# A change to a kernel

A Trainium2 kernel in raw Bass. Each change is traced through the code before it is run; then its result is given, and at the end why.

## The inputs

From the reference program:

~~~python
D_MODEL = 1024
BATCH = 1
SEQ = 512
DEPTH = 1
GRID_W = 64
CTX_LEN = 256
F_GROUPS = 4
F_GROUP_DIM = 128
F_WIDTH = F_GROUPS * F_GROUP_DIM
DN_HEADS = 8
DN_HEAD_DIM = 128
DN_WIDTH = DN_HEADS * DN_HEAD_DIM
DN_CHUNK = 64
SHORT_CONV = 5
N_DIR = 2
N_BRANCH = 2
COL_A = 0
COL_B = COL_A + N_DIR * DN_HEADS
COL_K = COL_B + N_DIR * DN_HEADS
COL_V = COL_K + DN_WIDTH
COL_Q = COL_V + DN_WIDTH
COL_Z = COL_Q + DN_WIDTH
COL_F = COL_Z + DN_WIDTH
COL_G = COL_F + F_WIDTH
IN_COLS = COL_G + N_BRANCH * D_MODEL
PEER_HEADS = 8
PEER_N_KEYS = 128
PEER_EXPERTS = PEER_N_KEYS * PEER_N_KEYS
PEER_KEY_DIM = 256
PEER_TOPK = 16
PEER_TOKEN_BLOCK = 128
N_MOD = 6
DEEPNORM_ALPHA = (2 * DEPTH) ** 0.25
DEEPNORM_BETA = (8 * DEPTH) ** -0.25
LN_EPS = 1e-6
RMS_EPS = 1e-6
L2_EPS = 1e-6
kernel_name = "hybrid_fnet_deltanet_peer_dit_layer"
_drawn_inputs = setup_inputs
def setup_inputs(seed: int = 0) -> dict:
    key = jax.random.key(seed)
    ks = jax.random.split(key, 20)
    def nrm(k, shape, s):
        return jax.random.normal(k, shape, jnp.float32) * s
    dir_shape = (DEPTH, N_DIR, DN_HEADS)
    dt = jnp.exp(jax.random.uniform(ks[9], dir_shape, jnp.float32, math.log(1e-3), math.log(1e-1)))
    return {
        'x': nrm(ks[0], (BATCH, SEQ, D_MODEL), 1.0),
        'c': nrm(ks[1], (BATCH, D_MODEL), 1.0),
        'ctx': nrm(ks[2], (BATCH, CTX_LEN, D_MODEL), 1.0),
        'c_ctx': nrm(ks[3], (D_MODEL,), 1.0),
        'w_ada': nrm(ks[4], (DEPTH, D_MODEL, N_MOD * D_MODEL), 0.5 * D_MODEL ** -0.5),
        'b_ada': nrm(ks[5], (DEPTH, N_MOD * D_MODEL), 0.02),
        'w_in': nrm(ks[6], (DEPTH, D_MODEL, IN_COLS), D_MODEL ** -0.5),
        'conv_w': nrm(ks[7], (DEPTH, SHORT_CONV, 3 * DN_WIDTH), SHORT_CONV ** -0.5),
        'a_log': jnp.log(jax.random.uniform(ks[8], dir_shape, jnp.float32, 1.0, 16.0)),
        'dt_bias': dt + jnp.log(-jnp.expm1(-dt)),
        'dn_norm_w': 1.0 + nrm(ks[10], (DEPTH, DN_HEAD_DIM), 0.02),
        'w_four': nrm(ks[11], (DEPTH, F_WIDTH, D_MODEL), F_WIDTH ** -0.5),
        'w_dn': nrm(ks[12], (DEPTH, DN_WIDTH, D_MODEL), DN_WIDTH ** -0.5),
        'w_out': nrm(ks[13], (DEPTH, D_MODEL, D_MODEL), DEEPNORM_BETA * D_MODEL ** -0.5),
        'ln_g': 1.0 + nrm(ks[14], (DEPTH, 2, D_MODEL), 0.02),
        'ln_b': nrm(ks[15], (DEPTH, 2, D_MODEL), 0.02),
        'peer_w_query': nrm(ks[16], (DEPTH, D_MODEL, PEER_HEADS * PEER_KEY_DIM), D_MODEL ** -0.5),
        'peer_sub_keys': nrm(ks[17], (DEPTH, PEER_HEADS, 2, PEER_N_KEYS, PEER_KEY_DIM // 2),
                             (PEER_KEY_DIM // 2) ** -0.5),
        'peer_u': nrm(ks[18], (DEPTH, PEER_EXPERTS, D_MODEL), D_MODEL ** -0.5),
        'peer_v': nrm(ks[19], (DEPTH, PEER_EXPERTS, D_MODEL), DEEPNORM_BETA * PEER_HEADS ** -0.5),
    }
def setup_inputs(seed=0):
    import zlib
    import numpy as np
    out = dict(_drawn_inputs(seed))
    spreads = {}
    factors = {'ctx': 8.0,
     'c_ctx': 8.0,
     'b_ada': 6.666,
     'a_log': 5.816,
     'dt_bias': 3.064,
     'dn_norm_w': 8.0}
    for name, (base, spread) in spreads.items():
        noise = np.random.default_rng([zlib.crc32(name.encode()), seed]).standard_normal(out[name].shape)
        drawn = base * np.exp(spread * noise) if base else spread * noise
        out[name] = __import__('jax').numpy.asarray(drawn.astype(out[name].dtype))
    for name, factor in factors.items():
        out[name] = (out[name] * factor).astype(out[name].dtype)
    return out
~~~

## The kernel

This version passes the check below. Parts that the changes do not touch are left out, as marked.

~~~python
import math
from contextlib import ExitStack
import numpy as np
import concourse.bass as bass
from concourse import mybir
F32 = mybir.dt.float32
F32R = mybir.dt.float32r
U32 = mybir.dt.uint32
ACT = mybir.ActivationFunctionType
ALU = mybir.AluOpType
AX = mybir.AxisListType
P = 128
D = 1024
KB = D // P
SEQ, CTX, GRID_W = 512, 256, 64
LAT = SEQ // P
CT = CTX // P
NCH = CT + LAT
H = 8
NDIR = 2
NU = NCH * NDIR
NG = NU // 4
TAPS = 5
# ... lines 24 to 29 left out
L2_EPS = 1e-6
# ... lines 31 to 35 left out
T_HEAD = 0
T_F = T_HEAD + 4 * H
T_FOUR = T_F + FG
T_MERGE = T_FOUR + 4
T_OUT = T_MERGE + 3 * KB
T_QUERY = T_OUT + KB
# ... lines 42 to 50 left out
ADA_FIRST = 2 * KB
ADA_ALL = 6 * KB
C_ID = 0
# ... lines 54 to 56 left out
C_ONE = C_LVL + LEVELS * 2 * P
# ... lines 58 to 85 left out
def bc(ap, n):
    shape = [int(s) for s in ap.shape]
    return ap.unsqueeze(len(shape)).to_broadcast([*shape, n])
# ... lines 89 to 101 left out
def layer_kernel(nc, A, dbg=None):
    stack = ExitStack()
    with stack:
# ... lines 105 to 108 left out
        bank = [stack.enter_context(nc.psum_tensor(f"bank{i}", [P, 512], F32)) for i in range(8)]
        buf = Map(nc, (nc.sbuf_base + 31) // 32 * 32, nc.sbuf_usable_end)
# ... lines 111 to 114 left out
        lat_hi = buf("lat_hi", [KB, SEQ], F32R)
        lat_lo = buf("lat_lo", [KB, SEQ], F32R)
        mods = buf("mods", [ADA_ALL, 2])
        b_ada = buf("b_ada", [ADA_ALL])
# ... lines 119 to 126 left out
        ident = cst[:, C_ID:C_ID + P]
        ones = cst[:, C_ONE:C_ONE + P]
        iota = cst[:, C_IOTA:C_IOTA + P]
        def u_dir(d):
            return cst[:, C_U + d * P:C_U + (d + 1) * P]
        def neg_dir(d):
            return cst[:, C_NEG + d * P:C_NEG + (d + 1) * P]
        after = buf.branch()
        dn = buf("dn", [H, SEQ])
        fou = buf.branch()
        ctx_hi = buf("ctx_hi", [KB, CTX], F32R)
        ctx_lo = buf("ctx_lo", [KB, CTX], F32R)
        ada = buf("ada", [2, KB * P])
        beta = buf("beta", [H * NU])
        gall = buf("gall", [H * NU])
        gcum = buf("gcum", [H * NU])
        kds = buf("kds", [H * NU])
        egl = buf("egl", [H * NU])
        cw = buf("cw", [TAPS, 3 * H])
        nrm_w = buf("nrm_w", [1])
# ... lines 147 to 153 left out
        alog = inp("alog", [16])
        expa = inp("expa", [16])
        sp = [inp(f"sp{i}", [H * NU]) for i in range(18)]
        cv = buf("cv", [2, SEQ])
# ... lines 158 to 164 stand in the diff
        rno = buf("rno", [4])
        Kn = buf("Kn", [NCH, P])
        Qn = buf("Qn", [LAT, P])
        Vt = buf("Vt", [NCH, P])
# ... lines 169 to 171 left out
        eN = buf("eN", [NU, P])
        dY = buf("dY", [NU, P])
        Lt = buf("Lt", [NU, P])
        att = buf("att", [2, NDIR, 2 * P])
        kTs = buf("kTs", [NU, P])
        qTs = buf("qTs", [2, NDIR, 2 * P])
        Kd = buf("Kd", [NU, P])
        Rd = buf("Rd", [NDIR, P])
        Vn = buf("Vn", [NDIR, P])
# ... lines 181 to 189 stand in the diff
        fourT = fou("fourT", [KB, SEQ])
        mer = fou.branch()
        fT = fou("fT", [FG, SEQ])
        fab = fou("fab", [FG, LAT, 2 * P])
        dft = fou("dft", [2, LAT, SEQ])
        low = after.branch()
        low.at += 4 * H * SEQ
# ... lines 197 to 250 left out
        split_done = sem("split_done")
        nhalf_set = sem("nhalf_set")
        cond_done = sem("cond_done")
        ada_mm = sem("ada_mm")
        mods_done = sem("mods_done")
# ... lines 256 to 269 left out
        gate_done = sem("gate_done")
        proj = sem("proj")
        conv_tap = sem("conv_tap")
        conv = sem("conv")
        silu = sem("silu")
        z_done = sem("z_done")
        sq_done = sem("sq_done")
        ssq = sem("ssq")
        rr_done = sem("rr_done")
        rn_done = sem("rn_done")
        tr = sem("tr")
        kn = sem("kn")
        trb = sem("trb")
        knt = sem("knt")
        vev = sem("vev")
        gst_done = sem("gst_done")
        gbc = sem("gbc")
        egc = sem("egc")
        dm = sem("dm")
        edm = sem("edm")
        kd_done = sem("kd_done")
# ... lines 291 to 295 left out
        nn = sem("nn")
# ... lines 297 to 304 left out
        state = sem("state")
        o_done = sem("o_done")
        sqo = sem("sqo")
# ... lines 308 to 312 left out
        rbc_done = sem("rbc_done")
        on_done = sem("on_done")
        dn_done = sem("dn_done")
# ... lines 316 to 371 left out
        def units(t):
            return t[:, :, :].rearrange("p (g d c) n -> p g d c n", g=NG, d=NDIR)
        def unit(d, chunk):
            return (chunk // 2) * 4 + d * 2 + chunk % 2
        def walk(d):
# ... lines 377 to 382 stand in the diff
            return nc.tensor.matmul(out, lo, rh, start=False, stop=stop)
        def w_block(slot, k):
            c = slice(k * P, (k + 1) * P)
            return w_hi[:, slot, c], w_lo[:, slot, c]
        block = stack.enter_context(nc.Block())
        @block.sync
        def _(sp_):
            def load_w(n, slot):
                sp_.dma_start(raw[:, slot, :], A["w"][n]).then_inc(raw_full[slot], 16)
            def load_ada(m, slot):
                sp_.dma_start(ada[:, slot, :], A["w_ada"][m]).then_inc(ada_full[slot], 16)
            sp_.dma_start(cond[:, :, :], A["cond"]).then_inc(ld_cond, 16)
            sp_.dma_start(b_ada[:, :], A["b_ada"]).then_inc(ld_cond, 16)
            load_ada(0, 0)
            load_ada(1, 1)
            for t in range(NCH):
                src = A["ctx"][t * P:(t + 1) * P, :] if t < CT else A["x"][(t - CT) * P:(t - CT + 1) * P, :]
                sp_.dma_start(xin[:, t, :], src).then_inc(ld_x[t], 16)
            sp_.dma_start(cst[:, :], A["cst"]).then_inc(ld_cst, 16)
            sp_.dma_start(ab_w[:, :, :], A["ab_w"]).then_inc(ld_ab, 16)
            sp_.dma_start(dtb[:, :], A["dtb"].partition_broadcast(P)).then_inc(ld_ab, 16)
            sp_.dma_start(alog[:, :], A["alog"].partition_broadcast(P)).then_inc(ld_ab, 16)
            sp_.dma_start(cw[:, :, :], A["cw"]).then_inc(ld_head, 16)
            sp_.dma_start(nrm_w[:, :], A["nrm_w"]).then_inc(ld_head, 16)
            load_w(0, 0)
            load_w(1, 1)
            with sp_.Fori(1, ADA_FIRST // 2) as i:
# ... lines 410 to 419 stand in the diff
                sp_.wait_ge(split_done, i + (n + 1))
                load_w(i + (n + 2), n % 2)
# ... lines 422 to 428 stand in the diff
                next_w(0, T_QUERY + j)
            with sp_.Fori(1, PH) as i:
                for j in range(4):
                    next_w(i * 4, T_QUERY + j)
# ... lines 433 to 442 left out
            def load_gl(q, slot):
                sp_.dma_start(gl[:, slot, :, :], gu_dram.rearrange("(q i) p t -> q p i t", i=4)[q]).then_inc(gl_full[slot], 16)
# ... lines 445 to 450 left out
            for j in range(2):
                sp_.wait_ge(gu_st[j], PK // 2 * 16)
# ... lines 453 to 484 left out
        def _(act):
            def hi(n, i, m, slot):
                act.wait_ge(raw_full[slot % RAW], (i * m[0] + m[1]) * 16)
                nc.scalar.copy(w_hi[:, slot, :], raw[:, slot % RAW, :]).then_inc(hi_done, 1)
            act.wait_ge(ld_cond, 32)
            nc.scalar.activation(cond_s[:, :, :], cond[:, :, :], ACT.Silu).then_inc(cond_done, 1)
            act.wait_ge(ld_ab, 48)
            nc.scalar.copy(ab_hi[:, :, :], ab_w[:, :, :]).then_inc(ab_split, 1)
            nc.scalar.activation(expa[:, :], alog[:, :], ACT.Exp).then_inc(gate_act, 1)
            act.wait_ge(mods_done, 2)
            for k in range(KB):
# ... lines 496 to 498 left out
                for s, (src, n0, n1_) in enumerate(((bank[k % 2][:, :], CTX, CTX + SEQ),
                                                    (bank[2 + k % 2][:, 0:CTX], 0, CTX))):
                    nc.scalar.activation(hm[:, k % 2, n0:n1_], src, ACT.Identity, bias=mods[:, k, s:s + 1],
                                         scale=mods[:, KB + k, s:s + 1]).then_inc(hin_mod, 1)
                act.wait_ge(hin_mod, 2 * k + 2)
                nc.scalar.copy(lat_hi[:, k, :], hm[:, k % 2, CTX:]).then_inc(hin_hi, 1)
                nc.scalar.copy(ctx_hi[:, k, :], hm[:, k % 2, 0:CTX]).then_inc(hin_hi, 1)
            for j in range(RING):
                hi(j, 0, (0, j // 2 + 1), j)
            act.wait_ge(gate_step, 5)
            nc.scalar.activation(sp[3][:, :], sp[2][:, :], ACT.Exp).then_inc(gate_act, 1)
            nc.scalar.activation(sp[4][:, :], sp[1][:, :], ACT.Exp, scale=-1.0).then_inc(gate_act, 1)
            act.wait_ge(gate_done, 4)
# ... lines 512 to 518 stand in the diff
                    nc.scalar.activation(dst[:, a:b], cv[:, o % 2, 0:b - a], ACT.Silu).then_inc(silu, 1)
# ... lines 520 to 553 stand in the diff
            act.wait_ge(dn_done, H)
            act.dma_start(dft[:, :, :, :], A["dft"]).then_inc(ld_dft, 16)
            for m in range(FG):
                act.wait_ge(f_mm, m + 1)
                nc.scalar.copy(fT[:, m, :], bank[m % 2][:, :]).then_inc(f_ev, 1)
                hi_n(T_F + RING + m)
            for m in range(FG):
                act.wait_ge(fy_mm, m + 1)
                nc.scalar.copy(fy_hi[:, m, :], bank[6 + m % 2][:, :]).then_inc(fy_h, 1)
            for m in range(H):
                nc.scalar.copy(dn_hi[:, m, :], dn[:, m, :]).then_inc(dnh, 1)
            for m in range(KB):
                act.wait_ge(four_mm, m + 1)
                nc.scalar.copy(fourT[:, m, :], bank[m % 2][:, :]).then_inc(four_ev, 1)
                if m % 2:
                    hi_n(T_FOUR + RING + m // 2)
            act.wait_ge(dnl, H)
            act.dma_start(x1[:, :, :], A["x"].rearrange("(b p) n -> p b n", p=P)).then_inc(ld_res, 16)
            with act.Fori(0, 2) as i:
                for m in range(4):
# ... lines 574 to 579 left out
                    nc.scalar.copy(mg_hi[:, bass.ds(i * 4 + m, 1), :], ma[:, 2:3, :]).then_inc(mgh, 1)
# ... lines 581 to 584 left out
            for m in range(KB):
                act.wait_ge(out_mm, m + 1)
                nc.scalar.activation(yT[:, m, :], bank[m % 2][:, :], ACT.Copy,
                                     scale=mods[:, 2 * KB + m, 0:1]).then_inc(yt_done, 1)
                hi_n(T_OUT + RING + m)
            for k in range(KB):
# ... lines 591 to 593 left out
                nc.scalar.activation(h2[:, k % 2, :], bank[k % 2][:, :], ACT.Identity, bias=mods[:, 3 * KB + k, 0:1],
                                     scale=mods[:, 4 * KB + k, 0:1]).then_inc(h2_mod, 1)
# ... lines 596 to 642 left out
            def act_c(i, y):
                act.wait_ge(cf_done, i + (y + 1))
                nc.scalar.copy(c_hi[:, y % 4, :], cf[:, y % 2, :]).then_inc(ch, 1)
# ... lines 646 to 657 left out
            for k in range(KB):
                nc.scalar.activation(acc[:, k, :], bank[k][:, :], ACT.Copy, scale=mods[:, 5 * KB + k, 0:1]).then_inc(fin, 1)
        @block.gpsimd
        def _(pool):
            def lo(slot, *count):
                pool.wait_ge(hi_done, *count)
                nc.gpsimd.tensor_sub(w_lo[:, slot, :], raw[:, slot % RAW, :],
                                     w_hi[:, slot, :].bitcast(F32)).then_inc(split_done, 1)
            nc.gpsimd.memset(nhalf[:, :], -0.5).then_inc(nhalf_set, 1)
            pool.wait_ge(nhalf_set, 1)
            pool.wait_ge(ln_var, 1)
# ... lines 669 to 689 stand in the diff
                k4 = kTs[:, :, :].rearrange("p (g d c) n -> p g d (c n)", g=NG, d=NDIR)
                for d in range(NDIR):
                    nc.gpsimd.tensor_mul(k4[:, :, d, :], knT[:, :].rearrange("p (g n) -> p g n", g=NG),
                                         e4[:, :, d, :]).then_inc(kts, 1)
                pool.wait_ge(knt, h * 3 + 3)
# ... lines 695 to 704 stand in the diff
            for n_norm in (1, 2):
                pool.wait_ge(ln_var, n_norm + 1)
                nc.gpsimd.tensor_tensor(rstd[:, 0:LAT], vare[:, 0:LAT], nhalf[:, 0:LAT], ALU.pow).then_inc(ln_rstd, 1)
            with pool.Fori(0, (T_ALL - T_QUERY - RING) // 4) as i:
                for j in range(4):
                    lo(j, i * 4 + (T_QUERY + RING + 1 + j))
# ... lines 711 to 713 left out
        def _(dve):
# ... lines 715 to 727 left out
            nc.vector.tensor_scalar(vare[:, :], mv[:, :, 1], LN_EPS, None, ALU.add).then_inc(ln_var, 1)
# ... lines 729 to 775 left out
            for d in range(NDIR):
                nc.vector.tensor_tensor(gv(gall)[:, d], gv(sp[14])[:, d], over_units(expa, d),
                                        ALU.mult).then_inc(gate_done, 1)
            link(nc.vector.tensor_scalar(sp[15][:, :], sp[4][:, :], 1.0, None, ALU.add))
            nc.vector.reciprocal(beta[:, :], sp[15][:, :]).then_inc(gate_done, 1)
            dve.wait_ge(cum_mm, 3)
            link(nc.vector.tensor_copy(gcum[:, :], bank[5][:, 0:H * NU]))
            nc.vector.tensor_tensor(sp[17][:, :], bank[5][:, H * NU:2 * H * NU], gcum[:, :],
                                    ALU.subtract).then_inc(gate_done, 1)
# ... lines 785 to 824 stand in the diff
                    dve.wait_ge(egc, h * 3 + (g + 1))
                    for q in range(4):
                        u = 4 * g + q
                        nc.vector.scalar_tensor_tensor(dY[:, u, :], bank[5 + g][:, q * P:(q + 1) * P],
                                                       gcum[:, bass.ds(h * NU + u, 1)], neg_dir(q // 2),
                                                       ALU.subtract, ALU.min).then_inc(dm, 1)
                dve.wait_ge(kk, h * 2 + 1)
                for g in range(NG):
                    dve.wait_ge(edm, h * 3 + (g + 1))
                    for q in range(4):
                        u, c = 4 * g + q, 2 * g + q % 2
                        nc.vector.scalar_tensor_tensor(Lt[:, u, :], bank[2 + c // 4][:, (c % 4) * P:(c % 4 + 1) * P],
                                                       beta[:, bass.ds(h * NU + u, 1)], dY[:, u, :],
                                                       ALU.mult, ALU.mult).then_inc(lt, 1)
                dve.wait_ge(kk, h * 2 + 2)
                d4 = dY[:, :, :].rearrange("p (g d c) n -> p g d (c n)", g=NG, d=NDIR)
# ... lines 841 to 846 stand in the diff
                        m = cst[:, bass.ds(lv * (2 * P) + C_LVL, 2 * P)].rearrange("p (d n) -> p d n", d=NDIR)
                        m = m.unsqueeze(2).to_broadcast([P, NDIR, 2, P])
                        nc.vector.tensor_tensor(units(eN)[:, g], bank[2 + g][:, :].rearrange(
                            "p (d c n) -> p d c n", d=NDIR, c=2), m, ALU.mult).then_inc(nn, 1)
                dve.wait_ge(kts, h * 4 + 4)
                masked(h, 0, h * 21)
                id4 = rep(ident, 4)
                for g in range(NG):
                    u4 = slice(4 * g, 4 * g + 4)
                    dve.wait_ge(nn, h * 21 + (g + 1))
                    nc.vector.tensor_tensor(dY[:, u4, :], eN[:, u4, :], id4, ALU.add).then_inc(y_done, 1)
                    dve.wait_ge(xy, h * 21 + (g + 1))
                    nc.vector.tensor_tensor(gX[:, u4, :], bank[5 + g][:, :].rearrange(b4, b=P), id4,
                                            ALU.add).then_inc(x_done, 1)
                def add_up(base, last):
                    for g in range(NG):
                        u4 = slice(4 * g, 4 * g + 4)
                        dve.wait_ge(xy, base + (g + 1))
                        if not last:
                            nc.vector.tensor_tensor(dY[:, u4, :], dY[:, u4, :], bank[2 + g][:, :].rearrange(b4, b=P),
                                                    ALU.add).then_inc(y_done, 1)
                        nc.vector.tensor_tensor(gX[:, u4, :], gX[:, u4, :], bank[5 + g][:, :].rearrange(b4, b=P),
                                                ALU.add).then_inc(x_done, 1)
# ... lines 870 to 874 left out
                for s in range(NCH):
# ... lines 876 to 880 left out
                    for d in range(NDIR):
                        u = unit(d, walk(d)[s])
                        dve.wait_ge(solve, h * 12 + (2 * s + d + 1))
                        nc.vector.tensor_scalar(Vn[:, d, :], bank[5 + d][:, 0:P], beta[:, bass.ds(h * NU + u, 1)],
                                                None, ALU.mult).then_inc(vn, 1)
                    if s < NCH - 1:
                        for d in range(NDIR):
# ... lines 888 to 890 left out
                            if s == 0:
                                nc.vector.tensor_copy(St[:, d, 0, :], new).then_inc(state, 1)
                            else:
                                dve.wait_ge(state, h * 10 + (2 * (s - 1) + d + 1))
# ... lines 895 to 909 stand in the diff
                dve.wait_ge(fab_mm, e + 1)
                nc.vector.tensor_copy(fab[:, e // 2, 2 * (e % 2):2 * (e % 2) + 2, :].rearrange("p a b -> p (a b)"),
                                      bank[2 + e % 4][:, :]).then_inc(fab_ev, 1)
            for m in range(FG):
                dve.wait_ge(fy_h, m + 1)
                nc.vector.tensor_sub(fy_lo[:, m, :], bank[6 + m % 2][:, :], fy_hi[:, m, :].bitcast(F32)).then_inc(fy_l, 1)
            for m in range(H):
                dve.wait_ge(dnh, m + 1)
                nc.vector.tensor_sub(dn_lo[:, m, :], dn[:, m, :], dn_hi[:, m, :].bitcast(F32)).then_inc(dnl, 1)
            dve.wait_ge(four_ev, KB)
            with dve.Fori(0, 2) as i:
                for m in range(4):
                    dve.wait_ge(sig, i * 8 + (2 * m + 1))
                    nc.vector.tensor_tensor(ma[:, 0, :], sg[:, 0, :], fourT[:, bass.ds(i * 4 + m, 1), :].rearrange("p o n -> p (o n)"),
                                            ALU.mult).then_inc(mer_v, 1)
                    dve.wait_ge(sig, i * 8 + (2 * m + 2))
                    dve.wait_ge(mer_mm, i * 12 + (3 * m + 3))
                    nc.vector.tensor_tensor(ma[:, 1, :], sg[:, 1, :], bank[3 * (m % 2) + 2][:, :],
                                            ALU.mult).then_inc(mer_v, 1)
                    dve.wait_ge(mer_v, i * 12 + (3 * m + 2))
                    nc.vector.tensor_tensor(ma[:, 2, :], ma[:, 0, :], ma[:, 1, :], ALU.add).then_inc(mer_v, 1)
                    dve.wait_ge(mgh, i * 4 + (m + 1))
                    nc.vector.tensor_tensor(mg_lo[:, bass.ds(i * 4 + m, 1), :], ma[:, 2:3, :],
                                            mg_hi[:, bass.ds(i * 4 + m, 1), :].bitcast(F32), ALU.subtract).then_inc(mgl, 1)
# ... lines 934 to 1092 left out
        def _(pe):
            mm, transpose = nc.tensor.matmul, nc.tensor.transpose
            def ada_tile(slot, out):
                for k in range(KB):
                    last = mm(out, ada[:, slot, k * P:(k + 1) * P], cond_s[:, k, :], start=k == 0, stop=k == KB - 1)
                last.then_inc(ada_mm, 1)
# ... lines 1099 to 1105 left out
            for k in range(KB):
                if k >= 2:
                    pe.wait_ge(hin_mod, 2 * (k - 1))
                for t in range(NCH):
                    dst = bank[2 + k % 2][:, t * P:(t + 1) * P] if t < CT else bank[k % 2][:, (t - CT) * P:(t - CT + 1) * P]
# ... lines 1111 to 1114 left out
            for t in range(NCH):
                xh, xl, c = (ctx_hi, ctx_lo, t) if t < CT else (lat_hi, lat_lo, t - CT)
                for k in range(KB):
                    last = mm3(bank[4][:, t * 32:(t + 1) * 32], xh[:, k, c * P:(c + 1) * P], xl[:, k, c * P:(c + 1) * P],
                               ab_hi[:, k, :], ab_lo[:, k, :], k == 0, k == KB - 1)
            last.then_inc(ab_mm, 1)
            pe.wait_ge(gate_done, 2)
            for d in range(NDIR):
                v = gall[:, :].rearrange("p (a d c) -> p d a c", d=NDIR, c=2)[:, d]
                o = bank[5][:, 0:H * NU].rearrange("p (a d c) -> p d a c", d=NDIR, c=2)[:, d]
# ... lines 1125 to 1171 stand in the diff
                    last = mm(bank[2 + c // 4][:, (c % 4) * P:(c % 4 + 1) * P], kc, kc, start=True, stop=True)
                last.then_inc(kk, 1)
                for c in range(LAT):
# ... lines 1175 to 1180 stand in the diff
                    for q in range(4):
                        last = transpose(bank[2 + g][:, q * P:(q + 1) * P], Lt[:, 4 * g + q, :], ident)
                    last.then_inc(n1, 1)
                for g in range(NG):
                    pe.wait_ge(nn, h * 21 + (g + 1))
                    for q in range(4):
                        last = transpose(bank[5 + g][:, q * P:(q + 1) * P], eN[:, 4 * g + q, :], ident)
                    last.then_inc(xy, 1)
                def level(done, last_level):
                    for g in range(NG):
# ... lines 1191 to 1209 left out
                pe.wait_ge(kd_done, h * 2 + 2)
                first = True
                for s in range(NCH):
                    lat = s >= CT
                    for d in range(NDIR):
# ... lines 1215 to 1217 left out
                        pe.wait_ge(state, h * 10 + (2 * (s - 1) + d + 1))
                        mm(bank[3 + d][:, 0:P], kTs[:, unit(d, c), :], St[:, d, (s - 1) % 2, :], start=True,
                           stop=True).then_inc(ks, 1)
                        if lat:
                            mm(bank[2][:, (c - CT) * P:(c - CT + 1) * P], St[:, d, (s - 1) % 2, :],
# ... lines 1223 to 1234 stand in the diff
                        if s < NCH - 1:
                            mm(bank[3 + d][:, 0:P], Kd[:, unit(d, c), :], Vn[:, d, :], start=True,
                               stop=True).then_inc(kdv, 1)
                        if lat:
                            end = s == NCH - 1 and d == 1
                            last = mm(bank[2][:, (c - CT) * P:(c - CT + 1) * P], Vn[:, d, :],
                                      att[:, (c - CT) // 2, d, (c % 2) * P:(c % 2 + 1) * P], start=False, stop=end,
# ... lines 1242 to 1255 stand in the diff
                    pe.wait_ge(dn_done, H)
                if m >= 2:
                    pe.wait_ge(f_ev, m - 1)
                for k in range(KB):
                    last = mm3(bank[m % 2][:, :], *w_block(m, k), lat_hi[:, k, :], lat_lo[:, k, :], k == 0, k == KB - 1)
# ... lines 1261 to 1293 left out
            with pe.Fori(0, 2) as i:
                for m in range(4):
                    for t in range(3):
# ... lines 1297 to 1300 left out
                        xh, xl = (lat_hi, lat_lo) if t < 2 else (dn_hi, dn_lo)
# ... lines 1302 to 1456 left out
~~~

## The check

Each version is built for the chip and then run in the instruction-level simulator with its race detector on. The run must end, and the outputs must be finite and agree with the reference within bounds. A version can fail by a data race, a semaphore race, a deadlock, NaN or inf, wrong values, a read of memory that it has not written, or a refusal by the build. The simulator fills memory that was never written with NaN and refuses most reads of bytes that still belong to an earlier tile.

## Change 1, to the kernel above

~~~diff
--- before.py
+++ after.py
@@ -158,7 +158,6 @@
         kT = buf("kT", [NCH * P])
         vT = buf("vT", [NCH * P])
         qT = buf("qT", [SEQ])
-        szT = buf("szT", [SEQ])
         rr = buf("rr", [2, 16])
         rn = buf("rn", [16])
         ro = buf("ro", [4])
@@ -181,9 +180,9 @@
         St = buf("St", [NDIR, 2, P])
         gst = gX
         sqv = Lt[:, :, :].rearrange("p a b -> p (a b)")
-        rst = kT[:, 0:LAT * P].rearrange("p (a b) -> p a b", a=LAT)
-        rbc = qT
-        onT = vT[:, 0:SEQ]
+        rst = kTs[:, 0:LAT, :]
+        rbc = kTs[:, LAT:2 * LAT, :].rearrange("p a b -> p (a b)")
+        onT = kTs[:, 2 * LAT:3 * LAT, :].rearrange("p a b -> p (a b)")
         fy_hi = ctx_hi[:, :, :].rearrange("p a b -> p (a b)").rearrange("p (a b) -> p a b", a=FG)
         fy_lo = ctx_lo[:, :, :].rearrange("p a b -> p (a b)").rearrange("p (a b) -> p a b", a=FG)
         fou.at += 4 * 2 * KB * CTX
@@ -377,6 +376,7 @@
             return [*range(NCH)] if d == 0 else [*range(CT - 1, -1, -1), *range(NCH - 1, CT - 1, -1)]
         def per_head(t, h):
             return t[:, bass.ds(h * NU, NU)]
+        P_BANK = (0, 7, 1, 0, 7, 1)
         def mm3(out, hi, lo, rh, rl, start, stop):
             nc.tensor.matmul(out, hi, rh, start=start, stop=False)
             nc.tensor.matmul(out, hi, rl, start=False, stop=False)
@@ -410,10 +410,13 @@
                 for j in range(2):
                     sp_.wait_ge(ada_mm, i * 2 + (j - 1))
                     load_ada(i * 2 + j, j)
+            for j in range(4):
+                sp_.wait_ge(split_done, j + 1)
+                load_w(j + 2, j % 2)
             with sp_.Fori(0, H) as h:
                 for j in range(4):
-                    sp_.wait_ge(split_done, h * 4 + (j + 1))
-                    load_w(h * 4 + (j + 2), j % 2)
+                    sp_.wait_ge(split_done, h * 4 + (j + 5))
+                    load_w(h * 4 + (j + 6), j % 2)
                     sp_.wait_ge(ada_mm, h * 4 + (ADA_FIRST + j - 1))
                     load_ada(h * 4 + (ADA_FIRST + j), j % 2)
             def next_w(i, n):
@@ -422,7 +425,7 @@
             def store_gu(i, x):
                 sp_.wait_ge(gelu, i + (x + 1))
                 sp_.dma_start(gu_dram[i + x], gu[:, x % 2, :]).then_inc(gu_st[x % 2], 16)
-            with sp_.Fori(0, (T_QUERY - T_F) // 2) as i:
+            with sp_.Fori(2, (T_QUERY - T_F) // 2) as i:
                 for j in range(2):
                     next_w(i * 2, T_F + j)
             for j in range(4):
@@ -512,7 +515,7 @@
             nc.scalar.activation(kds[:, :], sp[17][:, :], ACT.Exp).then_inc(gate_act, 1)
             act.wait_ge(cum_mm, 3)
             nc.scalar.activation(egl[:, :], bank[5][:, H * NU:2 * H * NU], ACT.Exp).then_inc(gate_act, 1)
-            with act.Fori(0, H) as h:
+            def activations(h):
                 for o, (dst, a, b) in enumerate(((kT, CTX, CTX + SEQ), (kT, 0, CTX),
                                                  (vT, CTX, CTX + SEQ), (vT, 0, CTX), (qT, 0, SEQ))):
                     act.wait_ge(conv, h * 5 + (o + 1))
@@ -520,34 +523,43 @@
                     if o in (1, 3, 4):
                         j = o // 2
                         hi(None, h, (2, 3 + j // 2), j)
-                act.wait_ge(dn_done, h)
                 act.wait_ge(proj, h * 6 + 6)
-                nc.scalar.activation(szT[:, :], bank[1][:, :], ACT.Silu).then_inc(z_done, 1)
                 hi(None, h, (2, 4), 3)
-                act.wait_ge(silu, h * 5 + 2)
+                nc.scalar.activation(dn[:, bass.ds(h, 1), :].rearrange("p o n -> p (o n)"), bank[1][:, :], ACT.Silu).then_inc(z_done, 1)
+                act.wait_ge(silu, h * 5 + 5)
                 nc.scalar.activation(sqv[:, 0:NCH * P], kT[:, :], ACT.Square).then_inc(sq_done, 1)
-                act.wait_ge(silu, h * 5 + 5)
                 nc.scalar.activation(sqv[:, NCH * P:NCH * P + SEQ], qT[:, :], ACT.Square).then_inc(sq_done, 1)
-                act.wait_ge(tr, h * 3 + 3)
-                nc.scalar.copy(Vt[:, 0:4, :].rearrange("p a b -> p (a b)"), bank[5][:, :]).then_inc(vev, 1)
-                nc.scalar.copy(Vt[:, 4:6, :].rearrange("p a b -> p (a b)"), bank[6][:, 0:CTX]).then_inc(vev, 1)
+            def exp_decay(h):
+                for g in range(NG):
+                    act.wait_ge(gbc, h * 3 + (g + 1))
+                    nc.scalar.activation(eN[:, 4 * g:4 * g + 4, :].rearrange("p a b -> p (a b)"), bank[5 + g][:, :],
+                                         ACT.Exp).then_inc(egc, 1)
+            def act_head(h, more):
                 act.wait_ge(trb, h * 2 + 1)
                 nc.scalar.copy(knT[:, 0:512], bank[2][:, :]).then_inc(knt, 1)
                 nc.scalar.copy(knT[:, 512:], bank[3][:, 0:CTX]).then_inc(knt, 1)
                 act.wait_ge(trb, h * 2 + 2)
                 nc.scalar.copy(qnT[:, :], bank[4][:, :]).then_inc(knt, 1)
                 for g in range(NG):
-                    act.wait_ge(gbc, h * 3 + (g + 1))
-                    nc.scalar.activation(eN[:, 4 * g:4 * g + 4, :].rearrange("p a b -> p (a b)"), bank[5 + g][:, :],
-                                         ACT.Exp).then_inc(egc, 1)
-                for g in range(NG):
                     act.wait_ge(dm, h * 12 + 4 * (g + 1))
                     v = dY[:, 4 * g:4 * g + 4, :].rearrange("p a b -> p (a b)")
                     nc.scalar.activation(v, v, ACT.Exp).then_inc(edm, 1)
+                act.wait_ge(tr, h * 3 + 3)
+                nc.scalar.copy(Vt[:, 0:4, :].rearrange("p a b -> p (a b)"), bank[5][:, :]).then_inc(vev, 1)
+                nc.scalar.copy(Vt[:, 4:6, :].rearrange("p a b -> p (a b)"), bank[6][:, 0:CTX]).then_inc(vev, 1)
+                if more:
+                    activations(h + 1)
                 act.wait_ge(o_done, h + 1)
-                nc.scalar.activation(sqv[:, 0:SEQ], bank[2][:, :], ACT.Square).then_inc(sqo, 1)
+                nc.scalar.activation(cv[:, 1, :], bank[2][:, :], ACT.Square).then_inc(sqo, 1)
+                if more:
+                    exp_decay(h + 1)
                 act.wait_ge(rbc_mm, h + 1)
-                nc.scalar.copy(rbc[:, :], bank[4][:, :]).then_inc(rbc_done, 1)
+                nc.scalar.copy(rbc, bank[4][:, :]).then_inc(rbc_done, 1)
+            activations(0)
+            exp_decay(0)
+            with act.Fori(0, H - 1) as h:
+                act_head(h, True)
+            act_head(H - 1, False)
             def hi_n(q, i=0, per=0):
                 act.wait_ge(raw_full[q % RAW], i * (per // 2 * 16) + (q // 2 + 1) * 16)
                 nc.scalar.copy(w_hi[:, q % RING, :], raw[:, q % RAW, :]).then_inc(hi_done, 1)
@@ -669,21 +681,15 @@
             nc.gpsimd.tensor_tensor(rstd[:, :], vare[:, :], nhalf[:, 0:NCH], ALU.pow).then_inc(ln_rstd, 1)
             for j in range(RING):
                 lo(j, j + 1)
-            with pool.Fori(0, H) as h:
-                for j in range(4):
-                    lo(j, h * 4 + (5 + j))
+            for j in range(4):
+                lo(j, 5 + j)
+            def inverse_norms(h):
                 pool.wait_ge(rr_done, h * 2 + 2)
                 nc.gpsimd.tensor_tensor(rn[:, 0:NCH + LAT], rr[:, 0, 0:NCH + LAT], nhalf[:, 0:NCH + LAT],
                                         ALU.pow).then_inc(rn_done, 1)
+            inverse_norms(0)
+            def pool_head(h, more):
                 pool.wait_ge(dn_done, h)
-                pool.wait_ge(gate_done, 5)
-                nc.gpsimd.tensor_copy(gst[:, :, :], bc(per_head(gall, h), P)).then_inc(gst_done, 1)
-                pool.wait_ge(kn, h * 3 + 2)
-                for d in range(NDIR):
-                    scale = per_head(kds, h).rearrange("p (g d c) -> p g d c", g=NG, d=NDIR)[:, :, d, :]
-                    nc.gpsimd.tensor_mul(units(Kd)[:, :, d, :, :],
-                                         Kn[:, :, :].rearrange("p (g c) n -> p g c n", g=NG),
-                                         bc(scale, P)).then_inc(kd_done, 1)
                 pool.wait_ge(knt, h * 3 + 2)
                 pool.wait_ge(egc, h * 3 + 3)
                 e4 = eN[:, :, :].rearrange("p (g d c) n -> p g d (c n)", g=NG, d=NDIR)
@@ -695,10 +701,27 @@
                 for d in range(NDIR):
                     nc.gpsimd.tensor_mul(qTs[:, :, d, :], qnT[:, :].rearrange("p (g n) -> p g n", g=2),
                                          e4[:, 1:NG, d, :]).then_inc(kts, 1)
+                pool.wait_ge(kn, h * 3 + 2)
+                for d in range(NDIR):
+                    scale = per_head(kds, h).rearrange("p (g d c) -> p g d c", g=NG, d=NDIR)[:, :, d, :]
+                    nc.gpsimd.tensor_mul(units(Kd)[:, :, d, :, :],
+                                         Kn[:, :, :].rearrange("p (g c) n -> p g c n", g=NG),
+                                         bc(scale, P)).then_inc(kd_done, 1)
+                if more:
+                    for j in range(2):
+                        lo(j, h * 4 + (9 + j))
                 pool.wait_ge(ro_done, h + 1)
                 nc.gpsimd.tensor_tensor(rno[:, :], ro[:, :], nhalf[:, 0:LAT], ALU.pow).then_inc(rno_done, 1)
+                if more:
+                    inverse_norms(h + 1)
                 pool.wait_ge(rno_done, h + 1)
                 nc.gpsimd.tensor_mul(rst, bc(rno[:, :], P), rep(ones, LAT)).then_inc(rst_done, 1)
+                if more:
+                    for j in range(2, 4):
+                        lo(j, h * 4 + (9 + j))
+            with pool.Fori(0, H - 1) as h:
+                pool_head(h, True)
+            pool_head(H - 1, False)
             with pool.Fori(0, (T_QUERY - T_F) // 4) as i:
                 for j in range(4):
                     lo(j, i * 4 + (T_F + RING + 1 + j))
@@ -785,40 +808,41 @@
             dve.wait_ge(gate_act, 5)
             dve.wait_ge(ld_head, 32)
             nc.vector.tensor_copy(sp[16][:, :], beta[:, :]).then_inc(gate_done, 1)
-            with dve.Fori(0, H) as h:
-                for o in range(5):
-                    kind, lat = o // 2, o % 2 == 0
-                    n_row, row = (SEQ // GRID_W, GRID_W) if lat else (1, CTX)
-                    src = bank[o % 2][:, 0:n_row * row].rearrange("p (r n) -> p r n", r=n_row)
-                    dst = cv[:, o % 2, 0:n_row * row].rearrange("p (r n) -> p r n", r=n_row)
-                    dve.wait_ge(silu, h * 5 + max(o - 1, 0))
-                    dve.wait_ge(proj, h * 6 + (o + 1))
-                    def tap(t):
-                        return cw[:, t, bass.ds(h + kind * H, 1)]
-                    nc.vector.tensor_scalar(dst, src, tap(TAPS // 2), None, ALU.mult).then_inc(conv_tap, 1)
-                    others = [t for t in range(TAPS) if t != TAPS // 2]
-                    for n, t in enumerate(others):
-                        s = t - TAPS // 2
-                        a, b = max(0, -s), row - max(0, s)
-                        dve.wait_ge(conv_tap, h * 20 + (4 * o + n + 1))
-                        nc.vector.scalar_tensor_tensor(dst[:, :, a:b], src[:, :, a + s:b + s], tap(t), dst[:, :, a:b],
-                                                       ALU.mult, ALU.add).then_inc(conv if n == 3 else conv_tap, 1)
-                dve.wait_ge(ada_mm, h * 4 + (ADA_FIRST + 4))
-                nc.vector.tensor_tensor(mods[:, bass.ds(h * 4 + ADA_FIRST, 4), :],
-                                        bank[7][:, 256:264].rearrange("p (a b) -> p a b", b=2),
-                                        bc(b_ada[:, bass.ds(h * 4 + ADA_FIRST, 4)], 2), ALU.add).then_inc(mods_done, 1)
+            def convolution(h, o):
+                kind, lat = o // 2, o % 2 == 0
+                n_row, row = (SEQ // GRID_W, GRID_W) if lat else (1, CTX)
+                src = bank[P_BANK[o]][:, 0:n_row * row].rearrange("p (r n) -> p r n", r=n_row)
+                dst = cv[:, o % 2, 0:n_row * row].rearrange("p (r n) -> p r n", r=n_row)
+                dve.wait_ge(silu, h * 5 + max(o - 1, 0))
+                dve.wait_ge(proj, h * 6 + (o + 1))
+                def tap(t):
+                    return cw[:, t, bass.ds(h + kind * H, 1)]
+                nc.vector.tensor_scalar(dst, src, tap(TAPS // 2), None, ALU.mult).then_inc(conv_tap, 1)
+                others = [t for t in range(TAPS) if t != TAPS // 2]
+                for n, t in enumerate(others):
+                    s = t - TAPS // 2
+                    a, b = max(0, -s), row - max(0, s)
+                    dve.wait_ge(conv_tap, h * 20 + (4 * o + n + 1))
+                    nc.vector.scalar_tensor_tensor(dst[:, :, a:b], src[:, :, a + s:b + s], tap(t), dst[:, :, a:b],
+                                                   ALU.mult, ALU.add).then_inc(conv if n == 3 else conv_tap, 1)
+            def decays(h):
+                nc.vector.tensor_copy(gst[:, :, :], bc(per_head(gall, h), P)).then_inc(gst_done, 1)
+            def square_norms(h):
                 dve.wait_ge(ssq, h + 1)
-                nc.vector.tensor_scalar(rr[:, 0, 0:NCH], bank[7][:, 0:NCH], L2_EPS, None, ALU.add).then_inc(rr_done, 1)
-                nc.vector.tensor_scalar(rr[:, 0, NCH:NCH + LAT], bank[7][:, NCH:NCH + LAT], float(P), P * L2_EPS,
-                                        ALU.mult, ALU.add).then_inc(rr_done, 1)
-                dve.wait_ge(tr, h * 3 + 2)
+                nc.vector.tensor_scalar(rr[:, 0, 0:NCH], bank[3][:, LAT:LAT + NCH], L2_EPS, None,
+                                        ALU.add).then_inc(rr_done, 1)
+                nc.vector.tensor_scalar(rr[:, 0, NCH:NCH + LAT], bank[3][:, LAT + NCH:LAT + NCH + LAT], float(P),
+                                        P * L2_EPS, ALU.mult, ALU.add).then_inc(rr_done, 1)
+            def dve_head(h, more):
+                dve.wait_ge(tr, h * 3 + 1)
                 dve.wait_ge(kd_done, h * 2)
                 dve.wait_ge(rn_done, h + 1)
                 b4 = "p (a b) -> p a b"
-                nc.vector.tensor_tensor(Kn[:, 0:4, :], bank[2][:, :].rearrange(b4, b=P), bc(rn[:, 0:4], P),
+                nc.vector.tensor_tensor(Kn[:, 0:4, :], bank[0][:, :].rearrange(b4, b=P), bc(rn[:, 0:4], P),
                                         ALU.mult).then_inc(kn, 1)
-                nc.vector.tensor_tensor(Kn[:, 4:6, :], bank[3][:, 0:CTX].rearrange(b4, b=P), bc(rn[:, 4:6], P),
+                nc.vector.tensor_tensor(Kn[:, 4:6, :], bank[1][:, 0:CTX].rearrange(b4, b=P), bc(rn[:, 4:6], P),
                                         ALU.mult).then_inc(kn, 1)
+                dve.wait_ge(tr, h * 3 + 2)
                 nc.vector.tensor_tensor(Qn[:, :, :], bank[4][:, :].rearrange(b4, b=P), bc(rn[:, 6:10], P),
                                         ALU.mult).then_inc(kn, 1)
                 for g in range(NG):
@@ -841,6 +865,10 @@
                 for g in range(2):
                     nc.vector.tensor_tensor(att[:, g, :, :], rep(bank[4][:, g * 256:(g + 1) * 256], NDIR),
                                             d4[:, g + 1, :, :], ALU.mult).then_inc(att_done, 1)
+                dve.wait_ge(ada_mm, h * 4 + (ADA_FIRST + 4))
+                nc.vector.tensor_tensor(mods[:, bass.ds(h * 4 + ADA_FIRST, 4), :],
+                                        bank[0][:, 0:8].rearrange("p (a b) -> p a b", b=2),
+                                        bc(b_ada[:, bass.ds(h * 4 + ADA_FIRST, 4)], 2), ALU.add).then_inc(mods_done, 1)
                 def masked(h, lv, base):
                     for g in range(NG):
                         dve.wait_ge(n1, base + (g + 1))
@@ -895,15 +923,30 @@
                                 nc.vector.scalar_tensor_tensor(St[:, d, s % 2, :], St[:, d, (s - 1) % 2, :],
                                                                egl[:, bass.ds(h * NU + u, 1)], new,
                                                                ALU.mult, ALU.add).then_inc(state, 1)
+                    if more and s:
+                        convolution(h + 1, s - 1)
+                if more:
+                    decays(h + 1)
                 dve.wait_ge(ssqo, h + 1)
+                if more:
+                    dve.wait_ge(ssq, h + 2)
                 nc.vector.tensor_scalar(ro[:, :], bank[3][:, 0:LAT], 1.0 / P, RMS_EPS, ALU.mult,
                                         ALU.add).then_inc(ro_done, 1)
+                if more:
+                    square_norms(h + 1)
                 dve.wait_ge(rbc_done, h + 1)
-                nc.vector.tensor_tensor(onT, bank[2][:, :], rbc[:, :], ALU.mult).then_inc(on_done, 1)
+                nc.vector.tensor_tensor(onT, bank[2][:, :], rbc, ALU.mult).then_inc(on_done, 1)
                 dve.wait_ge(z_done, h + 1)
                 dve.wait_ge(on_done, h + 1)
-                nc.vector.scalar_tensor_tensor(dn[:, h, :], onT, nrm_w[:, 0:1], szT[:, :], ALU.mult,
-                                               ALU.mult).then_inc(dn_done, 1)
+                o_h = dn[:, bass.ds(h, 1), :].rearrange("p o n -> p (o n)")
+                nc.vector.scalar_tensor_tensor(o_h, onT, nrm_w[:, 0:1], o_h, ALU.mult, ALU.mult).then_inc(dn_done, 1)
+            for o in range(5):
+                convolution(0, o)
+            decays(0)
+            square_norms(0)
+            with dve.Fori(0, H - 1) as h:
+                dve_head(h, True)
+            dve_head(H - 1, False)
             nc.vector.tensor_scalar(mods[:, 4 * KB:5 * KB, :], mods[:, 4 * KB:5 * KB, :], 1.0, None,
                                     ALU.add).then_inc(mods_done, 1)
             for e in range(2 * FG):
@@ -1125,47 +1168,59 @@
                 mm(o, u_dir(d), v, start=True, stop=True).then_inc(cum_mm, 1)
             mm(bank[5][:, H * NU:2 * H * NU], ones, gall[:, :], start=True, stop=True).then_inc(cum_mm, 1)
             pe.wait_ge(gate_done, 5)
-            with pe.Fori(0, H) as h:
-                o = 0
-                for j in range(4):
-                    pe.wait_ge(split_done, h * 4 + (j + 1))
-                    for lat in ((True, False) if j < 2 else (True,)):
-                        if o == 1:
+            def project(h, o, blocks):
+                j = (0, 0, 1, 1, 2, 3)[o]
+                xh, xl, n = (ctx_hi, ctx_lo, CTX) if o in (1, 3) else (lat_hi, lat_lo, SEQ)
+                for k in blocks:
+                    if k == 0:
+                        pe.wait_ge(split_done, h * 4 + (j + 1))
+                        if o == 0:
+                            pe.wait_ge(mods_done, h + 2)
+                        elif o == 2:
                             pe.wait_ge(z_done, h)
                         else:
-                            pe.wait_ge(conv, h * 5 + max(o - 1, 0))
-                        xh, xl, n = (lat_hi, lat_lo, SEQ) if lat else (ctx_hi, ctx_lo, CTX)
-                        for k in range(KB):
-                            last = mm3(bank[o % 2][:, 0:n], *w_block(j, k), xh[:, k, :], xl[:, k, :],
-                                       k == 0, k == KB - 1)
+                            pe.wait_ge(conv, h * 5 + max(o - 2, 0))
+                    last = mm3(bank[P_BANK[o]][:, 0:n], *w_block(j, k), xh[:, k, :], xl[:, k, :], k == 0, k == KB - 1)
+                    if k == KB - 1:
                         last.then_inc(proj, 1)
-                        o += 1
-                pe.wait_ge(state, h * 10)
-                for j in range(4):
+            def by_token(src, n, banks):
+                for c in range(n):
+                    last = transpose(bank[banks[c // 4]][:, (c % 4) * P:(c % 4 + 1) * P], src[:, c * P:(c + 1) * P], ident)
+                last.then_inc(tr, 1)
+            def squares(h):
+                pe.wait_ge(sq_done, h * 2 + 2)
+                for c in range(NCH + LAT):
+                    last = mm(bank[3][:, LAT + c:LAT + c + 1], sqv[:, c * P:(c + 1) * P], ones[:, 0:1],
+                              start=True, stop=True)
+                last.then_inc(ssq, 1)
+            def start_head(h):
+                pe.wait_ge(gst_done, h + 1)
+                pe.wait_ge(conv, h * 5 + 5)
+                for g in range(NG):
+                    for q in range(4):
+                        last = mm(bank[5 + g][:, q * P:(q + 1) * P], gst[:, 4 * g + q, :], u_dir(q // 2), start=True, stop=True)
+                    last.then_inc(gbc, 1)
+                pe.wait_ge(silu, h * 5 + 5)
+                pe.wait_ge(z_done, h + 1)
+                by_token(kT, NCH, (0, 1))
+            def pe_head(h, more):
+                def ada_next(j):
                     pe.wait_ge(ada_full[j % 2], h * 32 + (8 + j // 2 + 1) * 16)
-                    ada_tile(j % 2, bank[7][:, 256 + 2 * j:258 + 2 * j])
-                pe.wait_ge(dn_done, h)
-                for src, n, b0, count in ((kT, NCH, 2, 2), (qT, LAT, 4, 5), (vT, NCH, 5, 4)):
-                    pe.wait_ge(silu, h * 5 + count)
-                    for c in range(n):
-                        last = transpose(bank[b0 + c // 4][:, (c % 4) * P:(c % 4 + 1) * P], src[:, c * P:(c + 1) * P], ident)
-                    last.then_inc(tr, 1)
-                pe.wait_ge(sq_done, h * 2 + 2)
-                pe.wait_ge(mods_done, h + 3)
-                for c in range(NCH + LAT):
-                    last = mm(bank[7][:, c:c + 1], sqv[:, c * P:(c + 1) * P], ones[:, 0:1], start=True, stop=True)
-                last.then_inc(ssq, 1)
-                for src, n, b0, count in ((Kn, NCH, 2, 2), (Qn, LAT, 4, 3)):
+                    ada_tile(j % 2, bank[0][:, 2 * j:2 * j + 2])
+                def by_channel(src, n, b0, count):
                     pe.wait_ge(kn, h * 3 + count)
                     for c in range(n):
                         last = transpose(bank[b0 + c // 4][:, (c % 4) * P:(c % 4 + 1) * P], src[:, c, :], ident)
                     last.then_inc(trb, 1)
-                pe.wait_ge(gst_done, h + 1)
-                pe.wait_ge(vev, h * 2 + 2)
-                for g in range(NG):
-                    for q in range(4):
-                        last = mm(bank[5 + g][:, q * P:(q + 1) * P], gst[:, 4 * g + q, :], u_dir(q // 2), start=True, stop=True)
-                    last.then_inc(gbc, 1)
+                pe.wait_ge(dn_done, h)
+                by_token(qT, LAT, (4,))
+                by_channel(Kn, NCH, 2, 2)
+                ada_next(0)
+                by_channel(Qn, LAT, 4, 3)
+                ada_next(1)
+                pe.wait_ge(dm, h * 12 + 12)
+                by_token(vT, NCH, (5, 6))
+                ada_next(2)
                 pe.wait_ge(knt, h * 3 + 3)
                 for c in range(NCH):
                     kc = knT[:, c * P:(c + 1) * P]
@@ -1175,6 +1230,7 @@
                     last = mm(bank[4][:, c * P:(c + 1) * P], knT[:, (c + CT) * P:(c + CT + 1) * P],
                               qnT[:, c * P:(c + 1) * P], start=True, stop=True)
                 last.then_inc(kk, 1)
+                ada_next(3)
                 pe.wait_ge(lt, h * 12 + 12)
                 pe.wait_ge(att_done, h * 2 + 2)
                 for g in range(NG):
@@ -1223,12 +1279,16 @@
                                qTs[:, (c - CT) // 2, d, (c % 2) * P:(c % 2 + 1) * P], start=first, stop=False,
                                skip_group_check=True)
                             first = False
+                    if more:
+                        project(h + 1, s, range(0, 3))
                     for d in range(NDIR):
                         c = walk(d)[s]
                         if s:
                             pe.wait_ge(res, h * 10 + (2 * (s - 1) + d + 1))
                         rhs = Rd[:, d, :] if s else Vt[:, c, :]
                         mm(bank[5 + d][:, 0:P], gX[:, unit(d, c), :], rhs, start=True, stop=True).then_inc(solve, 1)
+                    if more:
+                        project(h + 1, s, range(3, 5))
                     for d in range(NDIR):
                         c = walk(d)[s]
                         pe.wait_ge(vn, h * 12 + (2 * s + d + 1))
@@ -1242,14 +1302,26 @@
                                       skip_group_check=True)
                             if end:
                                 last.then_inc(o_done, 1)
+                    if more:
+                        project(h + 1, s, range(5, KB))
                 pe.wait_ge(sqo, h + 1)
                 for c in range(LAT):
-                    last = mm(bank[3][:, c:c + 1], sqv[:, c * P:(c + 1) * P], ones[:, 0:1], start=True, stop=True)
+                    last = mm(bank[3][:, c:c + 1], cv[:, 1, c * P:(c + 1) * P], ones[:, 0:1], start=True, stop=True)
                 last.then_inc(ssqo, 1)
+                if more:
+                    squares(h + 1)
+                    start_head(h + 1)
                 pe.wait_ge(rst_done, h + 1)
                 for c in range(LAT):
                     last = mm(bank[4][:, c * P:(c + 1) * P], rst[:, c, :], ident, start=True, stop=True)
                 last.then_inc(rbc_mm, 1)
+            for o in range(6):
+                project(0, o, range(KB))
+            squares(0)
+            start_head(0)
+            with pe.Fori(0, H - 1) as h:
+                pe_head(h, True)
+            pe_head(H - 1, False)
             for m in range(FG):
                 pe.wait_ge(split_done, T_F + m + 1)
                 if m == 0:
~~~

### Trace

1. Hunks, in order.
- szT is dropped.
- rst, rbc and onT move from kT/qT/vT into kTs (12 units of 128).
- P_BANK = (0,7,1,0,7,1) is added.
- Sync prefetches weight tiles four further ahead, and the later loop starts at i=2.
- ACT is split into `activations`, `exp_decay` and `act_head`. Silu(z) goes into dn, the o squares go into cv[:,1], and the Vt copies move after `edm`.
- Pool gets `inverse_norms` and `pool_head`, with `lo` for later weight tiles.
- DVE convolves head h+1 inside the scan. Norms use bank 3, Kn comes from banks 0/1, and ada from bank 0.
- PE projects h+1 in the scan. The vT transpose moves after gbc, into banks 5/6. `pe.wait_ge(vev, h * 2 + 2)` disappears.

2. Weight ring. Sync loads tiles 0,1, then 2..5, then `h * 4 + (j + 6)`, which is 6..37. The later loop starts at i=2, n=32: it waits for split 37 and loads 38. No tile is skipped.
- ACT converts 4 tiles first, then 4 for each `activations`, 36 in all. Pool does 4+4+7·4 = 36, and the next count is `T_F + RING + 1` = 37. These agree.

3. Can the ring deadlock in head 0's scan? `activations(1)` converts tiles 8..11.
- Tiles 8 and 9 load on split 7 and 8, done before the loop. The ada waits between them are met in `pe_head(0)` before the scan.
- Tile 10 needs split 9 and tile 11 needs split 10. Both come from `for j in range(2): lo(j, h * 4 + (9 + j))`, placed before the `ro_done` wait.
- Tile 11 is issued before sync waits for ada of head 1. So ACT reaches the squares, `ssq` follows, and DVE passes `wait_ge(ssq, h + 2)`. No cycle.

4. Projection banks. o=3 reuses bank 0 after conv 5h+1, o=4 reuses bank 7 after 5h+2, and o=5 reuses bank 1 after 5h+3; each count is the convolution that read that bank.
- o=0 reuses bank 0 after mods_done h+2: two initial increments and one per earlier head, so ada in bank 0 has been read.
- o=2 waits for z_done h. o=1 waits for all five convolutions of the previous head.
- Project o runs at scan step o and its convolution at step o+1; project 3 needs only conv 0. The pipeline advances.

5. Bank 3 holds ssqo in columns 0:4 and ssq in 4:14. PE could write `squares(h+1)` while DVE reads ro. DVE first waits `ssq, h + 2`, and PE's next writes there are the Kn transposes, gated by `kn`, which follows both norm reads on DVE. Closed.

6. kTs aliases. rst uses units 0–3, rbc 4–7, onT 8–11, exactly 12. The last ks read precedes ssqo on PE, and rst waits on the chain ssqo, ro_done, rno_done. Pool refills kTs only after `pool.wait_ge(dn_done, h)`. Ordered.

7. sqv in Lt, 1280 of 1536 columns: the Square waits for all five silu, which follow projections issued after PE's Lt transposes. cv[:,1]: ACT read conv 3 and then waited for all five silu before the o Square, and DVE waits ssqo before any later convolution. dn[h] is a private slot; z is written before `z_done`, and in-place use on DVE reads it after that wait. gst over gX: DVE has waited for solve 12. These hold.

8. The removed vev wait. In the new PE head:
`pe.wait_ge(dm, h * 12 + 12)`, `by_token(vT, NCH, (5, 6))`, which increments tr to 3h+3.
ACT then reads those banks:
`act.wait_ge(tr, h * 3 + 3)`, `nc.scalar.copy(Vt[:, 0:4, :]..., bank[5][:, :]).then_inc(vev, 1)`, and the same from bank 6.
PE next writes bank 5 in
`pe.wait_ge(nn, h * 21 + (g + 1))`, `transpose(bank[5 + g][:, q * P:(q + 1) * P], eN[...], ident)`.
Does anything make that write wait for ACT's read?

9. The chain back from nn 1 at h=0: `masked` on DVE waits `n1` ≥ 1 and, before it, `kts` ≥ 4. n1 is PE after `lt` ≥ 12 and `att_done` ≥ 2. lt waits on `edm` 3, `kk`. kts is Pool after `knt` 3 and `egc` 3. mods waits ada_mm, which comes from PE and sync loads.
- From ACT the chain holds only knt, egc and edm. In `act_head` all three come before the Vt copies: the order is knt, edm, then `wait_ge(tr...)`, copies. Before the change the copies preceded knt and edm, and PE also waited for vev.
- An increment made before a copy says nothing of the copy's completion. ACT's first later increments, silu and hi_done, belong to head h+1 and wait for conv of the scan, or do not exist in the last head.

10. Could an unprinted line close it? The PE lines from the vT transpose to the eN transpose, the DVE lines from Kn through the first `masked`, and all of Pool's and ACT's head code are printed. The omitted lines on DVE and PE come after the first xy. None can order this write.

11. So PE's write of bank 5 at group 0 (and bank 6 at group 1) is unordered with ACT's read of the same bank. The Trainium skill's PSUM page says engines run unarbitrated there: a TensorE write and a ScalarE read on one bank and quadrant at once is a PSUM_COLLISION, so a semaphore must separate them. By time the copies probably finish early, as DVE must still do several Lt products, two att products and the mask; that is likelihood, not order.

12. The same missing wait bears on `rhs = Rd[:, d, :] if s else Vt[:, c, :]` at s=0: no printed wait on vev precedes it. Lines in the scan head are left out, so that one is not decided.

13. Remaining places. start_head(h+1) writes banks 5–7 after gst_done, which follows DVE's vn reads of 5 and 6, and after conv 5 for bank 7. kT transposes into 0/1 wait for z_done h+2 and conv 5. Kd is rewritten only after dn_done h. rn is rewritten after ro_done, well past its readers. No other fault stands out.

14. Forecast: counts and progress hold, and values would probably be right by timing. The fault to be met first is the unordered access to banks 5 and 6 in head 0, between ACT's Vt copies and PE's eN transposes. A race detector that follows semaphores should report it. The doubt left is whether the detector accepts it because the accesses do not overlap in time.

Verdict before the run: it fails with a data race (chance of passing: 15 in 100).

### Result

The version failed with a data race.

~~~text
PsumBankConflict: PSUM bank conflict (core 0): PE WRITE(bank5) and the earlier Activation READ(bank5) both use PSUM bank 5, partitions 0-31, and nothing orders them: the earlier instruction is Activation instruction #65 and engine PE is only synchronized with Activation instructions through #64.
Prior Instruction I-800 : ACT TensorCopy wait:S[tr]>=R[Activation_tmp_797] out=[dt.float32@Vt_112_set:[[768, 128], [1, 512]]] in=[dt.float32@bank5_set:[[512, 128], [1, 512]]]  update:S[vev]++1
Current Instruction I-4464 :  PE Matmult wait:S[nn]>=R[PE_tmp_4461] out=[dt.float32@bank5_set:[[512, 128], [1, 128]]] in=[dt.float32@cst_49_set:[[2944, 128], [1, 128]], dt.float32@eN_116_set:[[1536, 128], [1, 128]]] start_tensor_calc=True stop_tensor_calc=True is_transpose=True tile_size=(128, 128) tile_position=(0, 0) 
~~~

## Trying a fix

Steps 8 to 11 found it: the message's ACT TensorCopy `I-800`, which increments `vev`, reads bank5 into Vt; PE `I-4464`, waiting only on `nn`, overwrites that bank. PE is synchronized through Activation #64, but the copy is #65. The wait for both `vev` increments returns before the eN transposes.

~~~diff
--- before.py
+++ after.py
@@ -1238,4 +1238,5 @@
                         last = transpose(bank[2 + g][:, q * P:(q + 1) * P], Lt[:, 4 * g + q, :], ident)
                     last.then_inc(n1, 1)
+                pe.wait_ge(vev, h * 2 + 2)
                 for g in range(NG):
                     pe.wait_ge(nn, h * 21 + (g + 1))
~~~

Head h makes exactly two `vev` increments, so 2h+2 covers the reads of banks 5 and 6 and the Vt writes used at scan step 0. The copies need only `tr` 3h+3 and earlier ACT work, none of it behind this wait, so no cycle arises. The next `vev` increments follow a later PE `tr`. Bank, alias and ring orders recount cleanly; a fault behind left-out scan lines remains the main risk. Chance of passing: 80 in 100.

The patched version passed the check.

The pass confirms that waiting for both `vev` increments closes the reported conflict and lets the run end with values in bounds; the patched version was not run on a chip. The patch cures the fault. It gives up one overlap: the group 0 transposes into bank 5 now also wait for the copy out of bank 6. No run tested bank 6 alone, and the printed code shows no other place to mend.

## Why change 1 failed

The rule is the one on the Trainium skill's PSUM page: TensorE writing and ScalarE reading one bank and quadrant at once raises PSUM_COLLISION, so a semaphore must come between them. Before the change `pe.wait_ge(vev, h * 2 + 2)` stood before the gbc matmuls into bank 5, and the copies preceded the knt copies in ACT's program. A chip has no order there either in the failing version; whether the accesses meet in time is not run.

The trace in hindsight. The forecast was right, by the real cause. Steps 8 and 9 decided it.

Two steps, 1 and 9, are inexact, without effect on the verdict. Step 1 reads as if banks 5/6 were new for the vT transpose, but the kernel before the change already used them. Step 9 places egc in `act_head`; head h's egc is raised in `exp_decay(h)`, which ACT runs before `act_head(h, more)`, so it still precedes the copies. Its "only knt, egc and edm" also leaves out earlier ACT increments in the chain, such as `silu` and `sq_done` of head h; all of these are raised before the copies too.

Recounted: 4+4+7·4 = 36 tiles split, next count 37; sync loads 6..37 in the head loop; kTs 3·4 = 12 units; sqv 1280 of 1536.

The result settles step 14's doubt: the detector objects to missing order. Step 12's doubt, Vt read at s=0 without a printed vev wait, stays open for the failing version because lines are left out; in the patched version the added wait precedes that read on PE.

To carry over. When a PSUM evacuation moves later in one engine's program, or the next writer's wait for it is removed, find the next write of that bank and quadrant. Check that at least one increment that it waits for, directly or through other engines, is raised by the evacuation or ordered after its completion.
